# A change to a kernel

A Trainium2 kernel in raw Bass. Each change is traced through the code before it is run; then its result is given, and at the end why.

## The inputs

From the reference program:

~~~python
D_MODEL = 1024
BATCH = 1
SEQ = 512
DEPTH = 1
DEC_BATCH = 8
DEC_SEQ = 8
PAST_LEN = 2048
PAGE_SIZE = 128
HEAD_DIM = 64
MIX_WIDTH = D_MODEL
A_WIDTH = MIX_WIDTH // 2
B_WIDTH = MIX_WIDTH - A_WIDTH
A_HEADS = A_WIDTH // HEAD_DIM
B_HEADS = B_WIDTH // (2 * HEAD_DIM)
B_VDIM = 2 * HEAD_DIM
DILATIONS = ((128, 1), (512, 4), (2048, 16))
WINDOW_MAX = 2048
BAND_BLOCK = 128
D_FF = ((8 * D_MODEL // 3 + 127) // 128) * 128
ROPE_THETA = 10000.0
LN_EPS = 1e-5
RMS_EPS = 1e-5
DEEPNORM_ALPHA = (2.0 * DEPTH) ** 0.25
DEEPNORM_BETA = (8.0 * DEPTH) ** -0.25
FFN_RES = 0.5
N_ADA = 9
QKV_SPLITS = (A_WIDTH, 2 * A_WIDTH, 3 * A_WIDTH,
              3 * A_WIDTH + 2 * B_HEADS * HEAD_DIM,
              3 * A_WIDTH + 4 * B_HEADS * HEAD_DIM)
QKV_WIDTH = 3 * A_WIDTH + 4 * B_HEADS * HEAD_DIM + B_HEADS * B_VDIM
kernel_name = "hybrid_dilated_diff_attn_decoder_step"
_drawn_inputs = setup_inputs
def setup_inputs(seed: int = 0) -> dict:
    key = jax.random.key(seed)
    ks = jax.random.split(key, 24)
    f32 = jnp.float32
    n_pages = PAST_LEN // PAGE_SIZE
    n_pool = (DEC_BATCH * n_pages * 5) // 4
    w_buf = min(WINDOW_MAX, PAST_LEN)
    def nrm(k, shape, scale=1.0):
        return jax.random.normal(k, shape, f32) * scale
    perm = jax.random.permutation(ks[8], n_pool)
    page_table = perm[: DEC_BATCH * n_pages].reshape(DEC_BATCH, n_pages).astype(jnp.int32)
    return {
        "x_prompt": nrm(ks[0], (BATCH, SEQ, D_MODEL)),
        "x_sample": nrm(ks[1], (DEC_BATCH, DEC_SEQ, D_MODEL)),
        "c_prompt": nrm(ks[2], (BATCH, D_MODEL)),
        "c_sample": nrm(ks[3], (DEC_BATCH, D_MODEL)),
        "cache_win_k": nrm(ks[4], (DEPTH, DEC_BATCH, w_buf, A_HEADS, HEAD_DIM)),
        "cache_win_v": nrm(ks[5], (DEPTH, DEC_BATCH, w_buf, A_HEADS, HEAD_DIM)),
        "cache_diff_k": nrm(ks[6], (DEPTH, n_pool, PAGE_SIZE, B_HEADS, 2, HEAD_DIM)),
        "cache_diff_v": nrm(ks[7], (DEPTH, n_pool, PAGE_SIZE, B_HEADS, B_VDIM)),
        "page_table": page_table,
        "ln_g": 1.0 + nrm(ks[9], (DEPTH, 3, D_MODEL), 0.02),
        "ln_b": nrm(ks[10], (DEPTH, 3, D_MODEL), 0.02),
        "w_ada": nrm(ks[11], (DEPTH, D_MODEL, N_ADA * D_MODEL), D_MODEL ** -0.5),
        "b_ada": nrm(ks[12], (DEPTH, N_ADA * D_MODEL), 0.02),
        "ffn1_w_in": nrm(ks[13], (DEPTH, D_MODEL, 2 * D_FF), D_MODEL ** -0.5),
        "ffn1_w_out": nrm(ks[14], (DEPTH, D_FF, D_MODEL), DEEPNORM_BETA * D_FF ** -0.5),
        "ffn2_w_in": nrm(ks[15], (DEPTH, D_MODEL, 2 * D_FF), D_MODEL ** -0.5),
        "ffn2_w_out": nrm(ks[16], (DEPTH, D_FF, D_MODEL), DEEPNORM_BETA * D_FF ** -0.5),
        "w_qkv": nrm(ks[17], (DEPTH, D_MODEL, QKV_WIDTH), D_MODEL ** -0.5),
        "w_o": nrm(ks[18], (DEPTH, MIX_WIDTH, D_MODEL), DEEPNORM_BETA * MIX_WIDTH ** -0.5),
        "diff_lambda": nrm(ks[19], (DEPTH, 4, HEAD_DIM), 0.1),
        "subln_g": 1.0 + nrm(ks[20], (DEPTH, B_VDIM), 0.02),
    }
def setup_inputs(seed=0):
    import zlib
    import numpy as np
    out = dict(_drawn_inputs(seed))
    spreads = {}
    factors = {'diff_lambda': 3.619, 'subln_g': 29.619, 'cache_win_k': 3.828, 'cache_win_v': 3.541}
    for name, (base, spread) in spreads.items():
        noise = np.random.default_rng([zlib.crc32(name.encode()), seed]).standard_normal(out[name].shape)
        drawn = base * np.exp(spread * noise) if base else spread * noise
        out[name] = __import__('jax').numpy.asarray(drawn.astype(out[name].dtype))
    for name, factor in factors.items():
        out[name] = (out[name] * factor).astype(out[name].dtype)
    return out
~~~

## The kernel

This version passes the check below. Parts that the changes do not touch are left out, as marked.

~~~python
import math
from contextlib import ExitStack
import concourse.bass as bass
import numpy as np
from concourse import mybir
F32 = mybir.dt.float32
F32R = mybir.dt.float32r
I32 = mybir.dt.int32
ALU = mybir.AluOpType
ACT = mybir.ActivationFunctionType
AX_X = mybir.AxisListType.X
ds = bass.ds
P = 128
D = 1024
DB = D // P
NPR = 512
PT_ = NPR // P
NB = 8
NS = 8
NSM = NB * NS
T = NPR + NSM
TH = T // 2
TQ = T // 4
FF = 2816
FB = FF // P
HB = FB // 2
NC_ = 1 + NB
NM = 9
# ... lines 29 to 32 left out
PAST = 2048
# ... lines 34 to 55 left out
TILES = PT_ + 1
HALF = D // 2
GATES = (2, 5, 8)
PART = {0: 0, 1: 1, 3: 2, 4: 3, 6: 4, 7: 5}
MIX = 4
def constants():
# ... lines 62 to 74 left out
    row, col = np.arange(P)[:, None], np.arange(NPR)[None, :]
# ... lines 76 to 91 left out
def build(nc, x_prompt, x_sample, c_prompt, c_sample, win_k, win_v, diff_k, diff_v, page_table, ln_g, ln_b,
# ... lines 93 to 95 left out
    with ExitStack() as ctx:
        sems = {}
        def sem(name):
            if name not in sems:
                sems[name] = ctx.enter_context(nc.semaphore(name))
            return sems[name]
# ... lines 102 to 111 left out
        modT, _ = place("modT", [P, len(PART), DB, NC_])
# ... lines 113 to 118 left out
        x_tok, _ = place("x_tok", [P, TILES, D])
        xT, _ = place("xT", [P, DB, T], offset=xreg)
# ... lines 121 to 133 left out
        norm, o = place("norm", [P, TILES, 16], offset=treg - 960)
        assert o <= treg
        brow = [place(f"brow{n}", [P, 256], offset=w + DB * P * 4)[0]
# ... lines 137 to 181 left out
        S1, o = place("S1", [P, PAST + NSM], offset=treg)
# ... lines 183 to 216 left out
        ring_raw, ring_lo, ring_hi = [([None] * 7, [None] * 7) for _ in range(3)]
# ... lines 218 to 222 left out
        last_lo, o = place("last_lo", [P, 4, P], F32R, offset=o)
# ... lines 224 to 235 left out
        first_raw, _ = place("first_raw", [P, 4, P], offset=freg + (2 * HB - 2) * T * 4)
        first_lo, o = place("first_lo", [P, 4, P], F32R, offset=freg + (2 * HB - 2) * T * 4)
        first_hi, o = place("first_hi", [P, 4, P], F32R, offset=o)
# ... lines 239 to 241 left out
        def pairs(eng, n, body, tail=0, head=1):
# ... lines 243 to 249 left out
        STANDARD = 9
# ... lines 251 to 257 left out
        def load_chunk(ph, c, slot, src, nk):
            if not (isinstance(c, int) and c < 2):
                nc.sync.wait_ge(ph.lo, ph.base + c - 1)
            dst = w32[:, slot, 0:ph.width].rearrange("p (k n) -> p k n", k=nk)
# ... lines 262 to 282 left out
        def chunk_products(ph, slot, nk, xhi, xlo, k0, kall, banks, middle=None):
            pe = nc.tensor
            m = None
            for k in range(nk):
                kk = k0 + k
# ... lines 288 to 308 left out
        def first_scalar():
            eng = nc.scalar
            def upper(d):
                eng.wait_ge(sem("x_copied"), d + 1)
                eng.activation(hhi[:, d, 0:NPR], xT[:, d, 0:NPR], ACT.Identity, bias=modT[:, 0, d, 0:1],
                               scale=modT[:, 1, d, 0:1]).then_inc(sem("step_hhi"), 1)
            def lower(d):
                eng.wait_ge(sem("step_rest"), d + 1)
                eng.activation(hlo[:, d, 0:NPR], tmp[:, d % 2, 0:NPR], ACT.Identity, bias=modT[:, 0, d, 0:1],
                               scale=1.0).then_inc(sem("step_hlo"), 1)
# ... lines 319 to 357 left out
            eng.wait_ge(sem("cols"), 2)
# ... lines 359 to 367 left out
        def quarter_of(f, k, h):
            if f == 1:
                return hf[:, 4 * k:4 * k + 4, h * TH:(h + 1) * TH]
            return quarter1[:] if (k, h) == (1, 0) else quarters3[:, k + h]
        def fourth_sum(f):
            return quarter_of(f, 0, 1) if f else quarter_of(f, 1, 0)
        def first_sums_vector(f):
# ... lines 375 to 378 left out
            def lower(i):
                eng.wait_ge(sem("t_hi"), 4 * f + i)
                eng.tensor_tensor(sumlo[:, i - 1], t(i), sumhi[:, i - 1].bitcast(F32), ALU.subtract).then_inc(sem("t_lo"), 1)
            if f == 0:
                ring_lo_part(g, A11)
                eng.wait_ge(sem("t_quarter"), 2 * DB)
# ... lines 385 to 387 left out
            eng.tensor_tensor(t(2), q(1, 1), t(1), ALU.subtract).then_inc(sem("t_sum"), 1)
            eng.tensor_tensor(t(3), q(1, 1), q(0, 1), ALU.subtract).then_inc(sem("t_sum"), 1)
            eng.wait_ge(sem("t_sum"), 4 * f + 3)
# ... lines 391 to 399 stand in the diff
            ring_lo_part(g, S3)
            lower(1)
        def first_sums_scalar(f):
            eng = nc.scalar
            for i in (1, 2, 3):
                eng.wait_ge(sem("t_sum"), 4 * f + max(i, 3 if f == 0 and i == 2 else i))
                eng.activation(sumhi[:, i - 1], sums[:, i - 1], ACT.Copy).then_inc(sem("t_hi"), 1)
        def fourth_hi(f):
            eng = nc.scalar
            if f == 0:
                eng.wait_ge(in1.used, 2 * STANDARD)
            else:
                eng.wait_ge(sem("g_used"), count_before(group_of(1, "in", FIRST[1])))
            eng.wait_ge(sem("t_sum"), 4 * f + 4)
            eng.activation(hhi[:, 0:4, TH:T], fourth_sum(f), ACT.Copy).then_inc(sem("t_hi"), 1)
        def fourth_lo(f):
            eng = nc.vector
            eng.wait_ge(sem("t_hi"), 4 * f + 4)
            eng.tensor_tensor(hlo[:, 0:4, TH:T], fourth_sum(f), hhi[:, 0:4, TH:T].bitcast(F32),
                              ALU.subtract).then_inc(sem("t_lo"), 1)
# ... lines 420 to 431 stand in the diff
            split = lambda ap: ap.rearrange("p d (b s) -> p d b s", s=NS)
            for k in range(2):
                rows_ = slice(4 * k, 4 * k + 4)
                wide = lambda i: modT[:, i, rows_, 1:NC_].unsqueeze(3).to_broadcast([P, 4, NB, NS])
                hs = split(quarter_of(0, k, 1)[:, :, NPR - TH:TH])
                eng.tensor_tensor(hs, split(xT[:, rows_, NPR:T]), wide(1), ALU.mult).then_inc(sem("t_sample"), 1)
                eng.wait_ge(sem("t_sample"), 2 * k + 1)
                eng.tensor_tensor(hs, hs, wide(0), ALU.add).then_inc(sem("t_sample"), 1)
        gates_d = nc.dram_tensor("gates", [len(GATES), NSM + 1, D], F32, kind="Internal").ap()
        def gate_bias_loads():
            for n, i in enumerate(GATES):
                for j in range(4):
                    nc.sync.dma_start(brow[n][32 * j:32 * j + 32, :],
                                      b_ada[:, i * D + 256 * j:i * D + 256 * (j + 1)].to_broadcast([32, 256])).then_inc(sem("gate_rows"), 16)
        def gate_stores():
# ... lines 447 to 455 stand in the diff
        def stage_of(f, p, h):
            return 6 * f + 2 * p + h
        def gate_of(stage):
            if stage in (MIX, MIX + 1):
                return gate_mix1 if stage > MIX else gate_mix0
            p, h = divmod(stage % 6, 2)
            return gate_low if p != h else gate_high
        def gate_load(stage):
# ... lines 464 to 466 left out
            if n != 1:
                f, p = stage // 6, stage % 6 // 2
                eng.wait_ge(sem("u_lo"), FB * f + HB * (p + 1) - 1 + h)
            cols = slice(h * HALF, (h + 1) * HALF)
# ... lines 471 to 475 left out
        def x_loads(tiles):
            eng = nc.sync
            xp, xs = x_prompt.rearrange("b (t p) d -> p (b t) d", p=P), x_sample.rearrange("b s d -> (b s) d")
            eng.wait_ge(sem("t_quarter"), 2 * DB)
# ... lines 480 to 482 left out
            for t in tiles:
                if t < PT_:
                    eng.dma_start(x_tok[:, t, :], xp[:, t, :]).then_inc(sem("x_landed"), 16)
                else:
                    eng.dma_start(x_tok[0:NSM, t, :], xs).then_inc(sem("x_landed"), 16)
        def ln_rows(l):
            for row, src in zip(lnrow[l], (ln_g, ln_b)):
                nc.sync.dma_start(row[:], src[:, l, :].to_broadcast([P, D])).then_inc(sem("rows_landed"), 16)
        def tile_products(xhi, xlo, pair_, wh, wl, t, bank, first, last):
            m = None
            if t < PT_:
                for n, (x, w) in enumerate(((xhi, wh), (xlo, wh), (xhi, wl))):
                    m = nc.tensor.matmul(ps[:, bank, :], x, w, start=(first and n == 0), stop=(last and n == 2),
                                         skip_group_check=True)
            else:
                for n, w in enumerate((wh, wl)):
# ... lines 499 to 512 stand in the diff
            steps = []
            for q in range(2):
                g = group_of(f, "out", 4 * p + 2 * h + q)
                steps += [(g, i, 7 * q + n) for n, i in enumerate(operands(g))]
            return steps
        def out_product(f, p, h, step, t):
# ... lines 519 to 547 stand in the diff
                out_product(f, p, h, step, t)
        def out_first(f, p, h, steps):
            for tiles in (range(3), range(3, TILES)):
# ... lines 551 to 553 left out
        def mid_tensor(f):
# ... lines 555 to 557 left out
            out_by_block(f, 0, 1, steps[2:7])
            for t in range(TILES):
                out_tile(f, 0, 1, steps[7:], t)
# ... lines 561 to 570 stand in the diff
            if f == 0:
                turn_tile(0, PT_ - 1)
        def evacuate_tile(stage, t):
            eng = nc.vector
            n, h = tokens(t), stage % 2
# ... lines 576 to 582 stand in the diff
                elif mix or stage >= 6:
# ... lines 584 to 591 stand in the diff
                g, i, _ = out_steps(stage // 6, stage % 6 // 2, h)[-1]
                eng.wait_ge(sem("g_used"), count_before(g, i) + 1)
            eng.scalar_tensor_tensor(out=ps[:, bank, :], in0=ps[:, bank, :], scalar=1.0 if mix else 0.5,
                                     in1=gate_of(stage)[:, t // PT_, :], op0=ALU.mult, op1=ALU.mult).then_inc(sem(f"x_ev{h}"), 1)
            eng.wait_ge(sem(f"x_ev{h}"), tile_count(stage, t) - 1 - (t == PT_))
            def add(part_):
# ... lines 598 to 600 left out
            if t == PT_:
                add(0).then_inc(sem(f"x_ev{h}"), 1)
                eng.wait_ge(sem(f"x_ev{h}"), tile_count(stage, t) - 1)
            add(t // PT_).then_inc(sem(f"x_ev{h}"), 1)
        def norm_stage(l):
            return (2, MIX, 8)[l]
        def tile_stats(l, t, h):
            eng = nc.vector
            n = tokens(t)
            wait_evacuated(eng, norm_stage(l) + h, t)
# ... lines 611 to 617 stand in the diff
            evacuate_tile(norm_stage(l) + h, t)
            tile_stats(l, t, h)
# ... lines 620 to 634 stand in the diff
            tile_scale(l, t)
            eng.tensor_scalar(x_tok[0:n, t, :], x_tok[0:n, t, :], norm[0:n, t, 12:13], norm[0:n, t, 15:16],
                              ALU.subtract, ALU.mult).then_inc(sem("n_x"), 1)
        def turn_tile(l, t):
            pe = nc.tensor
            pe.wait_ge(sem("n_x"), 2 * (TILES * l + t + 1))
# ... lines 641 to 650 left out
        def tile_modulate(l, t, b):
# ... lines 652 to 657 left out
            for k in range(4):
                d = 4 * b + k
                eng.activation(tile_h(l, t, b)[:, k, :], ps[:, 6 + b, k * P:(k + 1) * P], ACT.Identity,
                               bias=modT[:, PART[3 * l + 3], d, 0:1],
                               scale=modT[:, PART[3 * l + 4], d, 0:1]).then_inc(sem("n_mod"), 1)
# ... lines 663 to 704 left out
        def affine_tile(l, t):
# ... lines 706 to 712 left out
            eng.scalar_tensor_tensor(out=x, in0=x, scalar=ALPHA, in1=g[0:n, :], op0=ALU.mult, op1=ALU.mult).then_inc(sem("x_aff"), 1)
            eng.wait_ge(sem("x_aff"), 2 * (TILES * l + t) + 1)
            eng.scalar_tensor_tensor(out=x, in0=b[0:n, :], scalar=ALPHA, in1=x, op0=ALU.mult, op1=ALU.add).then_inc(sem("x_aff"), 1)
        def out_scalar(f):
            g = group_of(f, "out", 4)
            for k in range(g, g + 4):
                for i in operands(k)[3 if k < g + 2 else 0:]:
                    ring_hi_part(k, i)
                if k == g:
                    for which in range(3):
                        next_parts(ring_hi_part, k, which)
        def out_vector(f):
            g = group_of(f, "out", 4)
# ... lines 726 to 738 stand in the diff
            for n in range(3):
                eng.activation(whi_c[n][:], w32_c[n][:], ACT.Copy).then_inc(qkv.hi, 1)
        def apart_lower(n):
# ... lines 742 to 744 left out
        def first_norm_vector():
            for t in range(TILES):
                half_done(0, t, 1)
                tile_normalise(0, t)
                if t < 3:
                    apart_lower(t)
                if t >= 1:
# ... lines 752 to 774 stand in the diff
            for half in range(2):
                for i in range(MODS_AHEAD):
                    first_products(i, half)
# ... lines 778 to 832 left out
        def standard_vector(j):
            eng = nc.vector
            last = j == STANDARD - 1
            if last:
# ... lines 837 to 842 stand in the diff
                ada_vector(MODS_AHEAD + j - 1)
            if not last:
                split_lo(in1, 2 * j + 3, 1)
# ... lines 846 to 861 left out
        A11, S2, S3, S1, A12, S4, A22 = range(7)
        FIRST = (STANDARD, 2)
        GROUPS = []
# ... lines 865 to 869 left out
        def operands(g):
            f, kind, n = GROUPS[g]
            if kind == "none":
                return ()
            if kind == "out":
                return (tuple(range(7)), (A11, S2, S3, S1), tuple(range(7)), (A12, S4, A22, A11))[n % 4]
            return (A11, S1, A12, A22) if n < FIRST[f] else tuple(range(7))
        def seven(g):
            f, kind, n = GROUPS[g]
            return kind == "in" and n >= FIRST[f]
        def group_of(f, kind, n):
# ... lines 881 to 891 stand in the diff
        def landed_by(g, i):
            part_ = loads_of(g)[i]
            return 16 * sum(list(loads_of(k).values()).count(part_) for k in range(g % 2, g + 1, 2))
# ... lines 895 to 907 stand in the diff
            wo_ = w_out.rearrange("l (k p) n -> p (l k) n", p=P)
            first = GROUPS.index((f, "in", STANDARD * (1 - f)))
            for g, (ffn, kind, n) in enumerate(GROUPS):
                if ffn != f or kind == "none":
                    continue
                if g == first:
                    if f == 0:
                        eng.wait_ge(sem("ada_used"), 2 * NM)
                    else:
                        eng.wait_ge(sem("m_hlo"), mix_parts(DB - 1))
                if g == first + 1:
# ... lines 919 to 935 stand in the diff
                        src = wo_[:, k, h * HALF:(h + 1) * HALF]
                        dst = dst.rearrange("p a n -> p (a n)")
                    else:
                        k0, c0 = (4 if i in (A12, A22) else 0), (FF if i in (S1, A22) else 0) + n * P
                        src = wi[:, k0:k0 + 4, c0:c0 + P]
                    eng.dma_start(dst, src).then_inc(landed_sem(g, i), 16)
                if kind == "out":
# ... lines 943 to 946 left out
                    if f == 1 and n == 0:
                        eng.wait_ge(sem("u_lo"), FB + HB)
                        ln_rows(1)
                    if f == 1 and n == 1:
                        eng.wait_ge(sem("x_aff"), 4 * TILES)
                    if n in (1, 2, 4, 6):
                        gate_load(stage_of(f, n // 4, {1: 0, 2: 1, 4: 0, 6: 1}[n]))
                    if f == 1 and n == 6:
                        eng.wait_ge(sem("g_used"), count_before(group_of(1, "out", 4)))
                        ln_rows(2)
        def ring_sums(g):
            eng = nc.gpsimd
# ... lines 959 to 967 stand in the diff
            eng.wait_ge(landed_sem(g, A22), landed_by(g, A22))
            eng.wait_ge(sem("g_sum"), done + 1)
            eng.tensor_tensor(raw(S1), raw(S1), raw(A22), ALU.add).then_inc(sem("g_sum"), 1)
            free(S2)
# ... lines 972 to 977 stand in the diff
            return sums_before(g) + {S3: 1, S1: 2, S2: 3, S4: 4}[i] if seven(g) and i in (S1, S2, S3, S4) else 0
        def ring_hi_part(g, i):
            eng = nc.scalar
            if summed(g, i):
# ... lines 982 to 990 stand in the diff
            eng.wait_ge(sem("g_hi"), count_before(g, i) + 1)
            if seven(g):
                read = {A11: 3, S2: 4, S3: 1, S1: 3, A12: 4, S4: 4, A22: 2}[i]
                eng.wait_ge(sem("g_sum"), sums_before(g) + read)
            before = max((k for k in range(g) if seven(k)), default=None)
            if i == A22 and seven(g) and before is not None:
                eng.wait_ge(sem("g_used"), count_before(before, A22) + 1)
            eng.tensor_tensor(lo_of(g, i)[:], raw_of(g, i)[:], hi_of(g, i)[:].bitcast(F32),
                              ALU.subtract).then_inc(sem("g_lo"), 1)
# ... lines 1000 to 1005 left out
        def first_units_tensor():
            pe = nc.tensor
            def operand(u, i, h):
                g = group_of(1, "in", u)
                k0, bank = (4 if i in (A12, A22) else 0), standard_banks(1, u) + (2 if i in (S1, A22) else 0)
                cols = slice(h * TH, (h + 1) * TH)
                m = None
                if h == 0:
                    pe.wait_ge(sem("g_lo"), count_before(g, i) + 1)
# ... lines 1015 to 1033 left out
                    operand(u, i, 1).then_inc(sem("g_used"), 1)
# ... lines 1035 to 1049 left out
                pe.wait_ge(sem("g_lo"), count_before(g, i) + 1)
# ... lines 1051 to 1072 left out
                m.then_inc(sem("g_used"), 1)
# ... lines 1074 to 1080 left out
            eng.wait_ge(sem("g_used"), count_before(group_of(f, "in", u), A11) + 1)
# ... lines 1082 to 1086 left out
        def gate_first(f, u):
            eng = nc.scalar
            s, _ = unit_buffers(u)
            eng.wait_ge(sem("g_used"), count_before(group_of(f, "in", u), A12) + 1)
            eng.activation(s[:, 0:TH], ps[:, unit_banks(u)[0], 0:TH], ACT.Silu).then_inc(sem("u_act"), 1)
        def gate_second(f, u):
            eng = nc.scalar
            s, _ = unit_buffers(u)
            wait_vector(eng, f, "c12", u)
            eng.activation(s[:, TH:T], s[:, TH:T], ACT.Silu).then_inc(sem("u_act"), 1)
# ... lines 1097 to 1123 left out
        def wait_scalar(eng, f, step, u):
            eng.wait_ge(sem("u_act"), scalar_steps().index((f, step, u)) + 1)
        def wait_vector(eng, f, step, u):
            eng.wait_ge(sem("u_vec"), vector_steps().index((f, step, u)) + 1)
# ... lines 1128 to 1145 stand in the diff
                _, kind, n = GROUPS[g]
                if kind == "out":
                    for i in operands(g)[3:]:
                        ring_hi_part(g, i)
# ... lines 1150 to 1158 left out
                ring_hi_part(g, A12)
                if n not in (HB, STANDARD * (1 - f)):
                    unit_hi(f, n - 1)
# ... lines 1162 to 1167 stand in the diff
                gate_second(f, n)
            unit_hi(f, FB - 1)
        def add_first(u, out):
            eng = nc.vector
            s, _ = unit_buffers(u)
            eng.tensor_tensor(out, ps[:, unit_banks(u)[1], 0:TH], s[:, TH:T], ALU.add).then_inc(sem("u_vec"), 1)
        def standard_mul(f, u):
# ... lines 1175 to 1178 left out
            eng.tensor_tensor(halves(s), halves(s), ps[:, b + 2:b + 4, 0:TH], ALU.mult).then_inc(sem("u_vec"), 1)
        def unit_mul(f, u):
            eng = nc.vector
            s, up = unit_buffers(u)
            eng.wait_ge(sem("g_used"), count_before(group_of(f, "in", u), A22) + 1)
# ... lines 1184 to 1188 left out
        def unit_lo(f, u):
# ... lines 1190 to 1192 left out
            row = f2[:, u % HB, :]
            eng.tensor_tensor(row[:, T:T + NSM], s[:, NPR:T], row[:, NPR:T].bitcast(F32), ALU.subtract)
            eng.tensor_tensor(row[:, T + NSM:2 * T], s[:, 0:NPR], row[:, 0:NPR].bitcast(F32), ALU.subtract).then_inc(sem("u_lo"), 1)
        def ffn_vector(f):
# ... lines 1197 to 1202 left out
            for g in range(group_of(f, "in", FIRST[f]), group_of(f, "out", 4)):
                _, kind, n = GROUPS[g]
# ... lines 1205 to 1232 left out
                eng.wait_ge(sem("g_used"), count_before(g, S2) + 1)
# ... lines 1234 to 1239 left out
                eng.wait_ge(sem("g_used"), count_before(g, S1) + 1)
                add_first(n, up[:, TH:T])
                wait_vector(eng, f, "c", n)
                eng.tensor_tensor(up[:, TH:T], up[:, TH:T], ps[:, unit_banks(n)[2], 0:TH], ALU.add).then_inc(sem("u_vec"), 1)
# ... lines 1244 to 1253 stand in the diff
        def ffn_tensor(f):
            if f == 0:
                for j in range(STANDARD):
# ... lines 1257 to 1278 left out
        def first_load(i, half):
            n = 2 * half + i
            wa = w_ada.rearrange("l (k p) n -> p (l k) n", p=P)
            dst = wada[n][:].rearrange("p a n -> p (a n)").rearrange("p (k n) -> p k n", k=DB)
# ... lines 1283 to 1294 left out
            m.then_inc(sem("ada_used"), 1)
# ... lines 1296 to 1298 left out
            eng.wait_ge(sem("ada_used"), n + 1)
# ... lines 1300 to 1308 left out
        def first_vector(i, half):
# ... lines 1310 to 1313 left out
            dst = modT[:, i, 4 * half:4 * half + 4, :]
# ... lines 1315 to 1323 left out
                eng.wait_ge(sem("ada_used"), n - 3)
# ... lines 1325 to 1336 left out
            m.then_inc(sem("ada_used"), 1)
        def ada_row(i):
            eng = nc.scalar
            eng.wait_ge(sem("ada_used"), 2 * i + 2)
# ... lines 1341 to 1351 left out
        def ada_vector(i):
# ... lines 1353 to 1356 left out
                eng.wait_ge(sem("gate_rows"), 16 * 4 * len(GATES))
# ... lines 1358 to 1361 left out
            dst = modT[:, PART[i], :, :].rearrange("p (j h) c -> p j h c", h=2)
# ... lines 1363 to 1417 left out
            pe.wait_ge(sem("cols"), 1)
# ... lines 1419 to 1439 left out
            eng.tensor_copy(colT[:, 0:121], ps[:, 7, 0:121]).then_inc(sem("cols"), 1)
            eng.wait_ge(sem("cols"), 1)
            eng.wait_ge(sem("rows_turned"), 3)
            eng.tensor_copy(xT[:, :, NPR:T], ps[:, 3, :].rearrange("p (k s) -> p k s", s=NSM)).then_inc(sem("cols"), 1)
# ... lines 1444 to 1448 left out
            eng.wait_ge(sem("cols"), 2)
# ... lines 1450 to 1453 left out
        def tokens(t):
            return P if t < PT_ else NSM
# ... lines 1456 to 1465 left out
        def qkv_sync(load):
# ... lines 1467 to 1474 left out
            def store(g):
                op, os_ = (flat(a) for a in outs[g])
                for t in range(PT_ + 1):
# ... lines 1478 to 1483 left out
                    dst = op[t * P:(t + 1) * P, :] if t < PT_ else os_
                    eng.dma_start(dst, src).then_inc(sem(f"kept{g}"), 16)
            eng.wait_ge(sem("g_used"), count_before(group_of(0, "out", 4)))
# ... lines 1487 to 1489 left out
            eng.wait_ge(sem("g_used"), count_before(group_of(1, "in", 0)))
# ... lines 1491 to 1556 left out
        def prompt_products(g, c, t):
            m = None
            whi_n, wlo_n = qkv_weights(4 * g + c)
            for k in range(2):
                kk = 2 * c + k
# ... lines 1562 to 1755 left out
        LAST = NB - 1
        VALUES_LAST = 1
# ... lines 1758 to 2141 left out
        def attend_vector():
# ... lines 2143 to 2179 left out
            def top(b, i):
                m, c = divmod(i, 4)
                w, o = chunk_keys(m, c), tile0(m, c) * P
                bias = past_a[:, o:o + w] if m == 0 else stat[:, 6:7].to_broadcast([P, w])
# ... lines 2184 to 2186 left out
            def body(b, run):
                for i in quarters(b):
# ... lines 2189 to 2197 left out
                    if c == 1 and alive(b - 1):
                        eng.wait_ge(sem("d_ot"), u - 1)
                        turned_o = ps[:, 4, P:2 * P].rearrange("p (f x) -> p f x", f=4)
                        cols = ds(b * NS + NPR - NS, NS)
# ... lines 2202 to 2260 left out
            cols = slice(LAST * NS + NPR, LAST * NS + NPR + NS)
# ... lines 2262 to 2274 left out
            def lower(d):
                eng.wait_ge(sem("m_hhi"), mix_parts(d))
                eng.tensor_tensor(hlo[:, d, 0:NPR], QT[:, d, 0:NPR], hhi[:, d, 0:NPR].bitcast(F32),
                                  ALU.subtract).then_inc(sem("m_hlo"), 1)
# ... lines 2279 to 2339 left out
        def mix_tensor():
            pe = nc.tensor
            def product(h, k, t):
                n = 4 * h + k // 2
                cols = slice(t * P, t * P + tokens(t))
# ... lines 2345 to 2413 left out
        def mix_scalar():
# ... lines 2415 to 2434 left out
            eng.activation(tmp[:, 1, 0:4 * NSM], ps[:, 4, 0:4 * NSM], ACT.Sqrt, bias=stat[:, 5:6], scale=1.0).then_inc(sem("r_std"), 1)
# ... lines 2436 to 2438 left out
            for d in range(4, DB):
                upper(d)
                if d == 4:
# ... lines 2442 to 2452 stand in the diff
        def _(sp):
            start_sync()
            standard_loads()
# ... lines 2456 to 2533 left out
~~~

## The check

Each version is built for the chip and then run in the instruction-level simulator with its race detector on. The run must end, and the outputs must be finite and agree with the reference within bounds. A version can fail by a data race, a semaphore race, a deadlock, NaN or inf, wrong values, a read of memory that it has not written, or a refusal by the build. The simulator fills memory that was never written with NaN and refuses most reads of bytes that still belong to an earlier tile.

## Change 1, to the kernel above

~~~diff
--- before.py
+++ after.py
@@ -391,9 +391,14 @@
             eng.tensor_tensor(fourth_sum(f), q(1, 0), t(2), ALU.subtract).then_inc(sem("t_sum"), 1)
             eng.wait_ge(sem("t_sum"), 4 * f + 4)
             if f == 1:
+                for i in (2, 3, 1):
+                    lower(i)
+                ring_lo_part(g, A11)
+                ring_lo_part(g, S2)
                 standard_mul(1, 0)
+                ring_lo_part(g, S3)
                 unit_lo(1, 0)
-                ring_lo_part(g, A11)
+                return
             lower(2)
             ring_lo_part(g, S2)
             lower(3)
@@ -420,12 +425,19 @@
         def quarters_scalar():
             eng = nc.scalar
             eng.wait_ge(sem("ada_used"), 2 * NM)
-            for d in range(DB):
-                k, row = divmod(d, 4)
+            for d in range(4):
                 bias, scale = modT[:, 0, d, 0:1], modT[:, 1, d, 0:1]
                 for h, n in ((0, TH), (1, NPR - TH)):
-                    eng.activation(quarter_of(0, k, h)[:, row, 0:n], xT[:, d, h * TH:h * TH + n], ACT.Identity, bias=bias,
+                    eng.activation(quarter_of(0, 0, h)[:, d, 0:n], xT[:, d, h * TH:h * TH + n], ACT.Identity, bias=bias,
                                    scale=scale).then_inc(sem("t_quarter"), 1)
+        def quarters_vector():
+            eng = nc.vector
+            eng.wait_ge(sem("ada_used"), 2 * NM)
+            for d in range(4, DB):
+                bias, scale = modT[:, 0, d, 0:1], modT[:, 1, d, 0:1]
+                for h, n in ((0, TH), (1, NPR - TH)):
+                    eng.tensor_scalar(quarter_of(0, 1, h)[:, d - 4, 0:n], xT[:, d, h * TH:h * TH + n], scale, bias,
+                                      ALU.mult, ALU.add).then_inc(sem("t_quarter"), 1)
         def quarters_pool():
             eng = nc.gpsimd
             eng.wait_ge(sem("ada_used"), 2 * NM)
@@ -447,9 +459,9 @@
             eng = nc.sync
             eng.wait_ge(sem("grow"), len(GATES))
             for n in range(len(GATES)):
+                eng.dma_start(gates_d[n, NSM, :].rearrange("(j c) -> j c", j=4), brow[n][0:P:32, :]).then_inc(sem("gate_rows"), 16)
                 for j in range(4):
                     cols = slice(256 * j, 256 * (j + 1))
-                    eng.dma_start(gates_d[n, NSM:NSM + 1, cols], brow[n][32 * j:32 * j + 1, :]).then_inc(sem("gate_rows"), 16)
                     dst = gates_d[n, 0:NSM, cols].rearrange("(b s) n -> b s n", s=NS)
                     eng.dma_start(dst, brow[n][32 * j + 1:32 * j + 1 + NB, :].unsqueeze(1).to_broadcast([NB, NS, 256])
                                   ).then_inc(sem("gate_rows"), 16)
@@ -499,14 +511,24 @@
                     m = nc.tensor.matmul(ps[:, bank, :], pair_, w, start=(first and n == 0), stop=(last and n == 1),
                                          skip_group_check=True)
             return m
+        SAMPLES_SECOND = (0, PT_) + tuple(range(1, PT_))
+        LAST_STAGE = 9
+        LAST_BANKS = (4, 5, 6, 3, 7)
+        def tile_order(stage):
+            return SAMPLES_SECOND if stage == LAST_STAGE else tuple(range(TILES))
+        def turn_in(stage, t):
+            return tile_order(stage).index(t)
         OUT_BANKS = {(0, 0): (3, 7, 4, 5, 6), (0, 1): (0, 1, 2, 3, 7), (1, 0): (3, 7, 0, 1, 2), (1, 1): (4, 5, 4, 5, 4)}
         MIX_BANKS = ((0, 1, 2, 3, 5), (4, 0, 1, 4, 3))
         def bank_of(stage, t):
             if stage in (MIX, MIX + 1):
                 return MIX_BANKS[stage - MIX][t]
+            if stage == LAST_STAGE:
+                return LAST_BANKS[turn_in(stage, t)]
             return OUT_BANKS[divmod(stage % 6, 2)][t]
         def tile_count(stage, t):
-            return (2 * TILES + 1) * (stage // 2) + 2 * (t + 1) + (t == PT_)
+            done = tile_order(stage)[:turn_in(stage, t) + 1]
+            return (2 * TILES + 1) * (stage // 2) + sum(2 + (n == PT_) for n in done)
         def wait_evacuated(eng, stage, t):
             eng.wait_ge(sem(f"x_ev{stage % 2}"), tile_count(stage, t))
         def out_steps(f, p, h):
@@ -519,29 +541,32 @@
             pe = nc.tensor
             g, i, kk = step
             stage = stage_of(f, p, h)
-            if t == 0:
+            turn = turn_in(stage, t)
+            if turn == 0:
                 pe.wait_ge(sem("g_lo"), count_before(g, i) + 1)
                 if h == 0 and kk == 0:
                     pe.wait_ge(sem("u_lo"), FB * f + HB * (p + 1) - 1)
                 if h == 0 and kk == HB - 1:
                     pe.wait_ge(sem("u_lo"), FB * f + HB * (p + 1))
                 if (p, h) == (1, 0) and kk == 0:
-                    wait_evacuated(pe, stage - 1, PT_)
+                    wait_evacuated(pe, stage - 1, tile_order(stage - 1)[-1])
             if (p, h) == (0, 1) and kk == 0 and t >= 3:
                 wait_evacuated(pe, stage - 1, t - 3)
-            if (p, h) == (1, 1) and kk == 0 and t >= 2:
+            if stage == LAST_STAGE and kk == 0 and turn >= 3:
+                wait_evacuated(pe, stage - 1, turn - 3)
+            elif (p, h) == (1, 1) and kk == 0 and t >= 2:
                 wait_evacuated(pe, stage, t - 2)
             flat = lambda w: w[:].rearrange("p a n -> p (a n)")
             cols, low = slice(t * P, t * P + tokens(t)), slice(T + NSM + t * P, min(2 * T, T + NSM + (t + 1) * P))
             m = tile_products(f2[:, kk, cols], f2[:, kk, low], f2[:, kk, NPR:T + NSM],
                               flat(hi_of(g, i)), flat(lo_of(g, i)), t, bank_of(stage, t), kk == 0, kk == HB - 1)
-            if kk == HB - 1 and t < PT_:
+            if kk == HB - 1 and turn < TILES - 1:
                 m.then_inc(sem(f"o_done{h}"), 1)
-            if t == PT_:
+            if turn == TILES - 1:
                 m.then_inc(sem("g_used"), 1)
         def out_by_block(f, p, h, steps):
             for step in steps:
-                for t in range(TILES):
+                for t in tile_order(stage_of(f, p, h)):
                     out_product(f, p, h, step, t)
         def out_tile(f, p, h, steps, t):
             for step in steps:
@@ -561,10 +586,10 @@
         def last_tensor(f):
             steps = out_steps(f, 1, 0)
             out_by_block(f, 1, 0, steps[:7])
-            for t in range(TILES):
+            for t in tile_order(stage_of(f, 1, 0)):
                 out_tile(f, 1, 0, steps[7:], t)
             steps = out_steps(f, 1, 1)
-            for t in range(TILES):
+            for t in tile_order(stage_of(f, 1, 1)):
                 out_tile(f, 1, 1, steps, t)
                 if f == 0 and 1 <= t < PT_:
                     turn_tile(0, t - 1)
@@ -576,7 +601,8 @@
             mix = stage in (MIX, MIX + 1)
             x = x_tok[0:n, t, h * HALF:(h + 1) * HALF]
             bank = bank_of(stage, t)
-            if t == 0:
+            turn = turn_in(stage, t)
+            if turn == 0:
                 eng.wait_ge(sem(f"gate_landed{h}"), 48 * (stage // 2 + 1))
                 if stage == 0:
                     eng.wait_ge(sem("x_landed"), 32 + 16 * TILES)
@@ -584,8 +610,8 @@
                     eng.wait_ge(sem("x_aff"), 2 * TILES * (1 if mix else 2))
                 if stage >= 2:
                     wait_evacuated(eng, stage - 2, PT_)
-            if t < PT_:
-                eng.wait_ge(sem(f"o_done{h}"), PT_ * (stage // 2) + t + 1)
+            if turn < TILES - 1:
+                eng.wait_ge(sem(f"o_done{h}"), PT_ * (stage // 2) + turn + 1)
             elif mix:
                 eng.wait_ge(sem("m_used"), h + 1)
             else:
@@ -611,7 +637,7 @@
             m = eng.bn_stats(out=norm[0:n, t, 6 * h:6 * h + 6], in_=x_tok[0:n, t, h * HALF:(h + 1) * HALF])
             if h == 1:
                 m.then_inc(sem("n_stats"), 1)
-                eng.wait_ge(sem("n_stats"), TILES * l + t + 1)
+                eng.wait_ge(sem("n_stats"), TILES * l + turn_in(norm_stage(l) + 1, t) + 1)
                 eng.bn_aggr(out=norm[0:n, t, 12:14],
                             in_=norm[0:n, t, 0:12].rearrange("p (a b) -> p a b", a=2)).then_inc(sem("n_mean"), 1)
         def half_done(l, t, h):
@@ -620,15 +646,16 @@
         def tile_spread(l, t):
             eng = nc.scalar
             n = tokens(t)
-            eng.wait_ge(sem("n_mean"), TILES * l + t + 1)
+            eng.wait_ge(sem("n_mean"), TILES * l + turn_in(norm_stage(l) + 1, t) + 1)
             eng.activation(norm[0:n, t, 14:15], norm[0:n, t, 13:14], ACT.Sqrt, bias=stat[0:n, 5:6],
                            scale=1.0).then_inc(sem("n_std"), 1)
         def tile_scale(l, t):
             eng = nc.vector
             n = tokens(t)
-            eng.wait_ge(sem("n_std"), TILES * l + t + 1)
+            turn = turn_in(norm_stage(l) + 1, t)
+            eng.wait_ge(sem("n_std"), TILES * l + turn + 1)
             eng.reciprocal(norm[0:n, t, 15:16], norm[0:n, t, 14:15]).then_inc(sem("n_x"), 1)
-            eng.wait_ge(sem("n_x"), 2 * (TILES * l + t) + 1 + l // 2)
+            eng.wait_ge(sem("n_x"), 2 * (TILES * l + turn) + 1 + l // 2)
         def tile_normalise(l, t):
             eng = nc.vector
             n = tokens(t)
@@ -726,13 +753,13 @@
             for k in range(g, g + 4):
                 for i in operands(k)[3 if k < g + 2 else 0:]:
                     if (k, i) == (g + 3, A11):
-                        for t in range(PT_):
-                            half_done(2 * f, t, 0)
+                        half_done(2 * f, tile_order(stage_of(f, 1, 0))[0], 0)
                     ring_lo_part(k, i)
                 if k == g:
                     for which in range(3):
                         next_parts(ring_lo_part, k, which)
-            half_done(2 * f, PT_, 0)
+            for t in tile_order(stage_of(f, 1, 0))[1:]:
+                half_done(2 * f, t, 0)
         def apart_upper():
             eng = nc.scalar
             eng.wait_ge(sem("apart_landed"), 48)
@@ -752,23 +779,26 @@
                     tile_lower(0, t - 1)
             sample_modulate(0)
             sample_lower(0)
+        def last_columns(turn):
+            return (slice(0, HALF), slice(HALF, D)) if turn == TILES - 1 else (slice(0, D),)
         def last_norm_vector():
             eng = nc.vector
             g, b = lnrow[2]
-            for t in range(TILES):
+            for turn, t in enumerate(SAMPLES_SECOND):
                 n = tokens(t)
                 x = x_tok[0:n, t, :]
                 half_done(2, t, 1)
-                if t == 0:
+                if turn == 0:
                     eng.wait_ge(sem("rows_landed"), 64 + 96)
-                eng.wait_ge(sem("n_mean"), 2 * TILES + t + 1)
+                eng.wait_ge(sem("n_mean"), 2 * TILES + turn + 1)
                 eng.scalar_tensor_tensor(out=x, in0=x, scalar=norm[0:n, t, 12:13], in1=g[0:n, :],
                                          op0=ALU.subtract, op1=ALU.mult).then_inc(sem("n_x"), 1)
                 tile_scale(2, t)
-                eng.scalar_tensor_tensor(out=x, in0=x, scalar=norm[0:n, t, 15:16], in1=b[0:n, :],
-                                         op0=ALU.mult, op1=ALU.add).then_inc(sem("y_done"), 1)
+                for cols in last_columns(turn):
+                    eng.scalar_tensor_tensor(out=x[:, cols], in0=x[:, cols], scalar=norm[0:n, t, 15:16], in1=b[0:n, cols],
+                                             op0=ALU.mult, op1=ALU.add).then_inc(sem("y_done"), 1)
         def last_norm_scalar():
-            for t in range(TILES):
+            for t in SAMPLES_SECOND:
                 tile_spread(2, t)
         def standard_first():
             pe = nc.tensor
@@ -837,6 +867,8 @@
                 first_sums_vector(0)
             else:
                 split_lo(in1, 2 * j + 2, 0)
+            if j == STANDARD - 2:
+                quarters_vector()
             eng.wait_ge(in1.used, 2 * j + 2)
             standard_mul(0, j)
             if 1 <= j <= MODS_WITHIN:
@@ -881,11 +913,22 @@
             return GROUPS.index((f, kind, n))
         def count_before(g, i=None):
             return sum(len(operands(k)) for k in range(g)) + (0 if i is None else operands(g).index(i))
+        SWAPPED = {A11: S3, S3: A11, S1: S2, S2: S1, A22: S4, S4: A22}
+        def swapped(g):
+            return GROUPS[g] == (1, "in", FIRST[1])
+        def slot_of(g, i):
+            return SWAPPED.get(i, i) if swapped(g) else i
         def last_user(g, i):
-            return max((k for k in range(g - 2, -1, -2) if i in operands(k)), default=None)
+            return max(((k, j) for k in range(g - 2, -1, -2) for j in operands(k) if slot_of(k, j) == slot_of(g, i)), default=None)
+        def wait_slot(eng, g, i):
+            before = last_user(g, i)
+            if before is not None:
+                eng.wait_ge(sem("g_used"), count_before(*before) + 1)
         def loads_of(g):
             if GROUPS[g][1] == "out":
                 return {i: 2 + i // 2 for i in operands(g)}
+            if swapped(g):
+                return {A11: 0, S1: 0, A22: 0, A12: 1}
             return {A11: 0, S1: 0, A12: 1, A22: 1} if GROUPS[g][1] == "in" else {}
         def landed_sem(g, i):
             return sem(f"g_landed{g % 2}{loads_of(g)[i]}")
@@ -895,13 +938,13 @@
         def sums_before(g):
             return 4 * sum(1 for k in range(g) if seven(k))
         def raw_of(g, i):
-            return first_raw if (g, i) == (0, S4) else ring_raw[g % 2][i]
+            return first_raw if (g, i) == (0, S4) else ring_raw[g % 2][slot_of(g, i)]
         def hi_of(g, i):
-            return first_hi if (g, i) == (0, S4) else ring_hi[g % 2][i]
+            return first_hi if (g, i) == (0, S4) else ring_hi[g % 2][slot_of(g, i)]
         def lo_of(g, i):
             if (g, i) == (0, S4):
                 return first_lo
-            return last_lo if i == A22 and seven(g) else ring_lo[g % 2][i]
+            return last_lo if i == A22 and seven(g) else ring_lo[g % 2][slot_of(g, i)]
         def ring_loads(f, w_in, w_out):
             eng = nc.sync
             wi = w_in.rearrange("l (k p) n -> p (l k) n", p=P)
@@ -919,17 +962,19 @@
                     if f == 0:
                         gate_stores()
                         eng.wait_ge(in1.used, 2 * STANDARD)
-                        eng.wait_ge(sem("gate_rows"), 16 * (4 + 8) * len(GATES))
+                        eng.wait_ge(sem("gate_rows"), 16 * (4 + 5) * len(GATES))
                     else:
                         eng.wait_ge(sem("m_used"), 2)
-                for i in operands(g) if kind == "out" else (A11, S1, A12, A22):
+                if swapped(g):
+                    wait_evacuated(eng, MIX, PT_)
+                    wait_evacuated(eng, MIX + 1, PT_)
+                for i in operands(g) if kind == "out" else (A11, S1, A22, A12) if swapped(g) else (A11, S1, A12, A22):
                     before = last_user(g, i)
-                    if before is not None:
-                        if i == A22 and seven(before):
-                            eng.wait_ge(sem("g_lo"), count_before(before, A22) + 1)
-                        else:
-                            eng.wait_ge(sem("g_used"), count_before(before, i) + 1)
-                    dst = ring_raw[g % 2][i][:]
+                    if before is not None and before[1] == A22 and seven(before[0]):
+                        eng.wait_ge(sem("g_lo"), count_before(*before) + 1)
+                    else:
+                        wait_slot(eng, g, i)
+                    dst = raw_of(g, i)[:]
                     if kind == "out":
                         p, h, q = n // 4, n // 2 % 2, n % 2
                         k = p * HB + 7 * q + operands(g).index(i)
@@ -959,9 +1004,7 @@
             raw = lambda i: raw_of(g, i)[:]
             done = sums_before(g)
             def free(i):
-                before = last_user(g, i)
-                if before is not None:
-                    eng.wait_ge(sem("g_used"), count_before(before, i) + 1)
+                wait_slot(eng, g, i)
             eng.wait_ge(landed_sem(g, A11), landed_by(g, A11))
             free(S3)
             eng.tensor_tensor(raw(S3), raw(A11), raw(S1), ALU.subtract).then_inc(sem("g_sum"), 1)
@@ -972,6 +1015,7 @@
             eng.wait_ge(sem("g_sum"), done + 2)
             eng.tensor_tensor(raw(S2), raw(S1), raw(A11), ALU.subtract).then_inc(sem("g_sum"), 1)
             free(S4)
+            eng.wait_ge(landed_sem(g, A12), landed_by(g, A12))
             eng.wait_ge(sem("g_sum"), done + 3)
             eng.tensor_tensor(raw(S4), raw(A12), raw(S2), ALU.subtract).then_inc(sem("g_sum"), 1)
         def summed(g, i):
@@ -982,9 +1026,7 @@
                 eng.wait_ge(sem("g_sum"), summed(g, i))
             elif i in (A11, A12) or GROUPS[g][1] == "out":
                 eng.wait_ge(landed_sem(g, i), landed_by(g, i))
-            before = last_user(g, i)
-            if before is not None:
-                eng.wait_ge(sem("g_used"), count_before(before, i) + 1)
+            wait_slot(eng, g, i)
             eng.activation(hi_of(g, i)[:], raw_of(g, i)[:], ACT.Copy).then_inc(sem("g_hi"), 1)
         def ring_lo_part(g, i):
             eng = nc.vector
@@ -1128,18 +1170,22 @@
         def next_parts(part, g, which):
             if g + 1 < len(GROUPS) and len(operands(g + 1)) > which:
                 part(g + 1, operands(g + 1)[which])
+        def sums_late(f, n):
+            return n in (FIRST[f], HB)
         def ffn_scalar(f):
             eng = nc.scalar
             if f == 0:
                 for j in range(STANDARD):
                     standard_scalar(j)
             else:
+                g = group_of(1, "in", FIRST[1])
+                ring_hi_part(g, A11)
+                first_sums_scalar(1)
+                ring_hi_part(g, S2)
+                ring_hi_part(g, S3)
                 eng.wait_ge(sem("g_used"), count_before(group_of(1, "in", 1)))
                 gate_both(1, 0)
-                first_sums_scalar(1)
                 unit_hi(1, 0)
-                for which in range(3):
-                    next_parts(ring_hi_part, group_of(1, "in", 1), which)
                 eng.wait_ge(sem("g_used"), count_before(group_of(1, "in", 2)))
                 gate_both(1, 1)
             for g in range(group_of(f, "in", FIRST[f]), group_of(f, "out", 4)):
@@ -1162,6 +1208,12 @@
                 ring_hi_part(g, S4)
                 ring_hi_part(g, A22)
                 next_parts(ring_hi_part, g, 0)
+                if sums_late(f, n):
+                    gate_first(f, n)
+                    gate_second(f, n)
+                    next_parts(ring_hi_part, g, 1)
+                    next_parts(ring_hi_part, g, 2)
+                    continue
                 next_parts(ring_hi_part, g, 1)
                 gate_first(f, n)
                 next_parts(ring_hi_part, g, 2)
@@ -1244,10 +1296,14 @@
                 if n == FIRST[f]:
                     fourth_lo(f)
                 ring_lo_part(g, A22)
-                next_parts(ring_lo_part, g, 0)
-                next_parts(ring_lo_part, g, 1)
+                if not sums_late(f, n):
+                    next_parts(ring_lo_part, g, 0)
+                    next_parts(ring_lo_part, g, 1)
                 eng.wait_ge(sem("g_used"), count_before(g, S4) + 1)
                 add_first(n, s[:, TH:T])
+                if sums_late(f, n):
+                    next_parts(ring_lo_part, g, 0)
+                    next_parts(ring_lo_part, g, 1)
                 next_parts(ring_lo_part, g, 2)
             unit_mul(f, FB - 1)
             unit_lo(f, FB - 1)
@@ -2442,11 +2498,14 @@
                     upper_samples(1)
         def end_sync():
             eng = nc.sync
-            for t in range(TILES):
-                eng.wait_ge(sem("y_done"), t + 1)
+            kept = 0
+            for turn, t in enumerate(SAMPLES_SECOND):
                 dst = y_prompt[0, t * P:(t + 1) * P, :] if t < PT_ else y_sample.rearrange("b s d -> (b s) d")
-                eng.dma_start(dst, x_tok[0:tokens(t), t, :]).then_inc(sem("y_kept"), 16)
-            eng.wait_ge(sem("y_kept"), 16 * TILES)
+                for cols in last_columns(turn):
+                    kept += 1
+                    eng.wait_ge(sem("y_done"), kept)
+                    eng.dma_start(dst[:, cols], x_tok[0:tokens(t), t, cols]).then_inc(sem("y_kept"), 16)
+            eng.wait_ge(sem("y_kept"), 16 * kept)
             for g in (1, 2, 4, 5):
                 eng.wait_ge(sem(f"kept{g}"), 16 * (PT_ + 1))
         @block.sync
~~~

### Trace

1. The hunks, in order.
 - `first_sums_vector`: for f=1, the three `lower` calls and the A11 and S2 lo parts move ahead of `standard_mul(1, 0)`. Touches sumlo and the ring slots; sems t_lo, g_lo.
 - `quarters_scalar` keeps d 0..3, and a new `quarters_vector` does d 4..7. Sem t_quarter.
 - `gate_stores`: one strided DMA replaces four. Sem gate_rows.
 - New `tile_order`, `turn_in` and `LAST_BANKS`; `tile_count`, `out_product`, `out_by_block`, `last_tensor`, `evacuate_tile` and the norm code count by turn. Sems x_ev, o_done, g_used, n_stats, n_mean, n_std, n_x; PSUM banks 3 to 7.
 - `out_vector` moves its `half_done` calls.
 - `last_norm_*` and `end_sync` use the new order, with the last tile in two halves. Sems y_done, y_kept.
 - `standard_vector` calls `quarters_vector` at j=7.
 - Ring slots are swapped for group (1, "in", 2). Sems g_landed, g_used, g_sum.
 - `ffn_scalar` and `ffn_vector` gain `sums_late` and an earlier `first_sums_scalar(1)`.

2. f=1 sums. Does the early vector work wait on something later on the scalar queue? Scalar now runs hi(A11), sums 1, 2, 3, hi(S2), hi(S3), then `gate_both(1, 0)`. Vector runs lower(2), waiting t_hi 6, then lower(3) at 7 and lower(1) at 5, then lo(A11), lo(S2), `standard_mul`, lo(S3), `unit_lo`. All hi parts that vector needs precede `gate_both`, and lo(S2) waits for g_sum +4, which needs, beside the group's own loads, (1, "in", 0) consumed by TensorE. The order of t_lo increments stays 2, 3, 1. No cycle in the printed lines.

3. Quarters. Scalar gives 4·2 = 8 increments and vector 4·2 = 8, so `wait_ge(sem("t_quarter"), 2 * DB)` = 16 is met only by all of them. The operands are fp32 SBUF with [P, 1] fp32 scalars, which VectorE accepts. Can vector stall for ever at j=7 on ada_used 18? `ada_vector` for the last module comes after it in the same pass. If the TensorE product of that module needed it there would be a cycle, but the consumer follows its product (`ada_row` waits 2·8+2 = 18). The chunk lo parts for unit 7 were split at j=6. The TensorE order here is left out, and nothing printed closes a cycle.

4. Gate stores. Loads give 3·4 and stores 3·(1+4), in all 27·16, and the wait is `16 * (4 + 5) * len(GATES)`, also 27·16. The source `brow[n][0:P:32, :]` steps partitions in dim 0, from which the Trainium skill says a DMA takes its partition; four rows of 256 fill the 1024 row. Closed.

5. Bank plan of stage 9 (f=1, p=1, h=1). Turns 0..4 are tiles 0, 4, 1, 2, 3 on banks 4, 5, 6, 3, 7. Stage 8 uses 3, 7, 0, 1, 2. Turn 3 reuses bank 3, held by stage 8 tile 0, and turn 4 reuses bank 7, held by tile 1. `wait_evacuated(pe, stage - 1, turn - 3)` names exactly these two. Bank 6 is new here, but stage 8 at kk = HB-1 already waited u_lo for unit 21, so no unit still reads it. The bank plan holds.

6. The waits around stage 9 tiles, turn by turn. The lines are `if stage == LAST_STAGE and kk == 0 and turn >= 3:` and then `elif (p, h) == (1, 1) and kk == 0 and t >= 2: wait_evacuated(pe, stage, t - 2)`. Is the `elif` shut off for stage 9? Its condition does not name the stage. Stage 9 has (p, h) = (1, 1), so it is reached whenever turn < 3.
 - Turn 0, t=0: the first test is false, and `t >= 2` is false. No wait.
 - Turn 1, t=4: the first test is false (1 < 3). The `elif` has (1, 1), kk=0 at the first step of `out_steps` (7·0+0), and 4 >= 2, so it is taken: `wait_evacuated(pe, 9, 2)`.

7. The value waited for. `tile_count(9, 2)`: `turn_in(9, 2)` is 3, so done = (0, 4, 1, 2), giving 11·4 + 2 + 3 + 2 + 2 = 53 on x_ev1. The odd stages 1, 3, 5 and 7 give 44 in all. Stage 9 tile 0 adds 2, making 46.

8. Can x_ev1 reach 53 otherwise? Its printed increments come from `evacuate_tile` on vector. After tile 0, `last_norm_vector` takes t=4, turn 1, whose evacuation does `wait_ge(sem("o_done1"), PT_ * 4 + 1 + 1)` = 18. Four earlier odd stages gave 16 and stage 9 tile 0 gave 17. The 18th is attached to the product of tile 4 at kk = HB-1, and TensorE issues it only after the wait for 53. TensorE's stream is in order at that wait, and of stage 9 only tile 0 precedes it in `for t in tile_order(stage_of(f, 1, 1))`. Vector waits for o_done1 = 18, TensorE for x_ev1 = 53. The cycle closes on every schedule.

9. Is stage 3 of f=0 affected? There the order is plain: t=2 waits for tile 0, t=3 for tile 1, t=4 for tile 2, each earlier. That stage still works, so the fault waits until the end of the second FFN.

10. Swapped slots. In group (1, "in", 2), A11 lies in slot S3, S1 in S2 and A22 in S4. The pool's S3 goes to slot A11 after `wait_slot` on the earlier A11 user, and S2 and S4 likewise wait for S1 and A22. The next group of that parity loads A11 after (g, S3) is used, since `last_user` compares slots. Part 0 counts three loads and `landed_by` counts three; S4 adds a wait for A12's own part. Could these early loads satisfy the earlier group's wait on the same semaphore? They wait for both mix stages to be evacuated first; whether the earlier wait has passed by then depends on vector and scalar lines left out. That remains possible but unproved.

11. `sums_late`. Scalar issues hi(S4), hi(A22), hi(next 0), then `gate_first` (A12 used) and `gate_second` (the c12 add, which needs S4 used). Vector has issued lo(S4) and lo(A22) before waiting for S4. TensorE needs no next-group part for S4. No cycle.

12. Norm and output counts. Stage 9 turns feed n_stats 10+turn+1, and n_mean, n_std and n_x follow the same order; y_done reaches 6 with the halves, and `kept` counts 6. Consistent, but beyond turn 0 reached only after step 8's point.

13. Forecast. The certain fault is the TensorE wait at stage 9, turn 1, for the evacuation of tile 2, which that queue computes two turns later. The semaphore question of step 10 is only possible. The run should stop with TensorE at x_ev1 >= 53 and vector at o_done1 >= 18: a deadlock.

Verdict before the run: it deadlocks (chance of passing: 3 in 100).

### Result

The version deadlocked.

~~~text
DeadlockException: Deadlock detected!
simulate(): machine quiescent with 56 timeline(s) still parked — deadlock:
  core 0 I-10207: parked on SemWait { wait: SyncWait { sync_type: semaphore, id: 235, ant_name: Some("o_done1"), wait_mode: sem_ge_imm, wait_value: Some(18), wait_reg: None }, receive_overhead_ns: 7 }
  core 0 I-21172: parked on SemWait { wait: SyncWait { sync_type: semaphore, id: 174, ant_name: Some("x_ev1"), wait_mode: sem_ge_imm, wait_value: Some(53), wait_reg: None }, receive_overhead_ns: 29 }
[cut]
~~~

## Trying a fix

Steps 6 to 8 of the trace found this fault. I-10207 is the wait for `o_done1` at 18, I-21172 the wait for `x_ev1` at 53; the remaining parked entries are cut. The repair must keep stage 9 out of the `elif` on every turn, leaving stage 3's wait intact.

~~~diff
--- before.py
+++ after.py
@@ -553,6 +553,7 @@
             if (p, h) == (0, 1) and kk == 0 and t >= 3:
                 wait_evacuated(pe, stage - 1, t - 3)
-            if stage == LAST_STAGE and kk == 0 and turn >= 3:
-                wait_evacuated(pe, stage - 1, turn - 3)
+            if stage == LAST_STAGE:
+                if kk == 0 and turn >= 3:
+                    wait_evacuated(pe, stage - 1, turn - 3)
             elif (p, h) == (1, 1) and kk == 0 and t >= 2:
                 wait_evacuated(pe, stage, t - 2)
~~~

Stage 9 now waits only at turns 3 and 4, for stage 8 tiles 0 and 1, the holders of banks 3 and 7. Its other banks, 4, 5 and 6, differ from each other and from stage 8's, so no wait within stage 9 is needed. Stage 3 is unchanged. The new risk is the code beyond the old stop: the last turns, their norm counts and their output stores. Their printed counts agree, and the early-load question of step 10 was not reported before this stop. Chance of passing: 86 in 100.

The patched version passed the check.

The run confirms that the deadlock is gone and that no second fault lay behind it in the simulator; the patched version was not run on a chip. The patch cures the fault and gives up no part of the change. "Stage 9 now waits only at turns 3 and 4" is true of evacuation waits alone: at turn 0 `out_product` still waits for `g_lo`. "On every turn" asked for more than was needed: in the failed version stage 9 met the `elif` condition only at turn 1, with t = 4. The order of the early loads in step 10 was not tested alone.

## Why change 1 failed

A semaphore wait on an in-order queue can be met only by work that does not itself depend on something later on that queue. This comes from the code's order and counts. Before the change every stage that `out_product` serves took its tiles from 0 to 4, so in `wait_evacuated(pe, stage, t - 2)` tile t - 2 always came earlier. A chip would hang too, since each queue stops at its unmet semaphore wait.

The trace in hindsight. The forecast was right, by the real cause. Steps 6 to 8 decided it, and they hold on recount and by the message. Step 5's bank guards hold as well. Step 3 leaned on a left-out TensorE order, and step 10 left a semaphore question open on left-out lines. The patched version passes with both places unchanged, so neither stops the simulator's run there; step 10's doubt is no fault that the checker reports.

To carry over. When a loop's tile order is permuted, recheck every wait indexed by tile number, including an `elif` that still catches the new stage: the work that it waits for must not depend on anything later on the waiting queue in the new order.
